# A change to a kernel

A Trainium2 kernel in Tile for eight cores. Each change is traced through the code before it is run; then its result is given, and at the end why.

## The inputs

From the reference program:

~~~python
D_MODEL = 1024
BATCH = 1
SEQ = 512
DEPTH = 2
CHUNK = 64
N_A = DEPTH // 2
N_B = DEPTH - N_A
HGRN_EXPAND = 128
HGRN_HEADS = D_MODEL // 128
HGRN_FDIM = HGRN_HEADS * HGRN_EXPAND
HGRN_VDIM = D_MODEL // HGRN_HEADS
DIFF_HEADS = D_MODEL // 128
DIFF_HEAD_DIM = D_MODEL // DIFF_HEADS // 2
Q_BLOCK = 128
REL_BUCKETS = 32
REL_MAX_DIST = 128
D_FF = 4 * D_MODEL
EPS = 1e-6
NEG_INF = -1e30
kernel_name = "yoco_hgrn2_diffattn_trunk"
_drawn_inputs = setup_float32
def setup_float32(seed: int = 0) -> dict:
    key = jax.random.key(0)
    ks = jax.random.split(key, 24)
    D = D_MODEL
    def w(k, shape, fan_in):
        return jax.random.normal(k, shape, jnp.float32) * fan_in ** -0.5
    def gain(k, shape):
        return 1.0 + 0.05 * jax.random.normal(k, shape, jnp.float32)
    return {
        "x": jax.random.normal(ks[0], (BATCH, SEQ, D), jnp.float32),
        "a_norm_pre": gain(ks[1], (N_A, D)),
        "a_norm_post": gain(ks[2], (N_A, D)),
        "a_w_in": w(ks[3], (N_A, D, 2 * HGRN_FDIM + 2 * D), D),
        "a_lb": 0.1 * jax.random.normal(ks[4], (N_A, HGRN_FDIM), jnp.float32),
        "a_gate_norm": gain(ks[5], (N_A, HGRN_VDIM)),
        "a_w_out": w(ks[6], (N_A, D, D), D),
        "kv_norm": gain(ks[7], (D,)),
        "w_kv": w(ks[8], (D, 2 * D), D),
        "b_norm_pre": gain(ks[9], (N_B, D)),
        "b_norm_post": gain(ks[10], (N_B, D)),
        "b_w_q": w(ks[11], (N_B, D, D), D),
        "b_lambda": 0.1 * jax.random.normal(ks[12], (N_B, 4, DIFF_HEAD_DIM), jnp.float32),
        "b_subln": gain(ks[13], (N_B, 2 * DIFF_HEAD_DIM)),
        "b_w_out": w(ks[14], (N_B, D, D), D),
        "rel_bias": 0.2 * jax.random.normal(ks[15], (REL_BUCKETS, 2 * DIFF_HEADS), jnp.float32),
        "mlp_norm_pre": gain(ks[16], (DEPTH, D)),
        "mlp_norm_post": gain(ks[17], (DEPTH, D)),
        "mlp_w_up": w(ks[18], (DEPTH, D, D_FF), D),
        "mlp_w_down": w(ks[19], (DEPTH, D_FF, D), D_FF),
    }
def setup_float32(seed=0):
    import zlib
    import numpy as np
    out = dict(_drawn_inputs(seed))
    spreads = {}
    factors = {'b_norm_pre': 4.135}
    for name, (base, spread) in spreads.items():
        noise = np.random.default_rng([zlib.crc32(name.encode()), seed]).standard_normal(out[name].shape)
        drawn = base * np.exp(spread * noise) if base else spread * noise
        out[name] = __import__('jax').numpy.asarray(drawn.astype(out[name].dtype))
    for name, factor in factors.items():
        out[name] = (out[name] * factor).astype(out[name].dtype)
    return out
def setup_inputs():
    return {k: jnp.asarray(v).astype(jnp.bfloat16) for k, v in setup_float32(0).items()}
~~~

## The kernel

This version passes the check below.

~~~python
import math
from contextlib import ExitStack
import numpy as np
import ml_dtypes
import concourse.bass as bass
import concourse.tile as tile
from concourse import mybir
BF = mybir.dt.bfloat16
F32 = mybir.dt.float32
U8 = mybir.dt.uint8
ACT = mybir.ActivationFunctionType
ALU = mybir.AluOpType
AX = mybir.AxisListType
ALL8 = ("core_a", "core_b", "hbm")
GROUP = [list(range(8))]
EPS = 1e-6
LAM_INIT = 0.8 - 0.6 * math.exp(-0.3 * 1)
NEG = -1e30
NCH = 4
BPC = 8 // NCH
def input_shard_spec():
    return {
        "x": (None, ALL8, None),
        "b_w_q": (None, None, ALL8),
        "mlp_w_up": (None, None, ALL8),
        "mlp_w_down": (None, ALL8, None),
        "rel_bias": (None, ALL8),
    }
def _level_masks():
    m = np.zeros((128, 7, 64), np.uint8)
    for lv in range(7):
        h = 1 << lv
        for c in range(64):
            blk = c // h
            m[blk * 2 * h: blk * 2 * h + h, lv, c] = 1
    return m.reshape(128, 7 * 64)
def _bucket_onehot():
    r = np.arange(-511, 129)
    half, max_exact = 16, 8
    ret = np.where(r > 0, half, 0)
    n = np.abs(r)
    nf = np.maximum(n, 1).astype(np.float32)
    large = max_exact + (
        np.log(nf / np.float32(max_exact)) / np.float32(math.log(128 / max_exact)) * np.float32(half - max_exact)
    ).astype(np.int32)
    large = np.minimum(large, half - 1)
    b = ret + np.where(n < max_exact, n, large)
    oh = np.zeros((32, 640), np.float32)
    oh[b, np.arange(640)] = 1.0
    return oh.astype(ml_dtypes.bfloat16)
def kernel(tc: tile.TileContext, ins: dict, outs: list) -> None:
    nc = tc.nc
    with ExitStack() as ctx:
        W = ctx.enter_context(tc.sbuf_pool(name="w", bufs=1))
        S = ctx.enter_context(tc.sbuf_pool(name="s", bufs=1))
        R = ctx.enter_context(tc.sbuf_pool(name="r", bufs=2))
        PS = ctx.enter_context(tc.psum_pool(name="ps", bufs=8))
        DR = ctx.enter_context(tc.tile_pool(name="dr", bufs=1, space=bass.MemoryType.DRAM))
        cnt = [0]
        cnt_ag = [0]
        def nm(p):
            cnt[0] += 1
            return f"{p}{cnt[0]}"
        last_exp = [None]
        def nosync(a, b):
            tc.add_manual_dep(a.ins, b.ins.name, mybir.DependencyInfo(mybir.DependencyClass.NoSync, mybir.DependencyReason.DATA), reason="order")
        def psum(shape, dt=F32):
            return PS.tile(shape, dt, name=nm("ps"), tag="mm")
        pid = nc.sync.partition_id()
        xr = S.tile([64, 1024], BF, name="xr", tag="xr")
        nc.sync.dma_start(out=xr[:], in_=ins["x"][0, :, :])
        ident = W.tile([128, 128], BF, name="ident")
        nc.scalar.dma_start(out=ident[:], in_=nc.inline_tensor(np.eye(128, dtype=np.float32).astype(ml_dtypes.bfloat16), name="c_ident")[:, :])
        vr = S.tile([75, 128], BF, name="vr")
        vecs = [
            ("a_norm_pre", 0), ("a_norm_post", 0), ("mlp_norm_pre", 0), ("mlp_norm_post", 0),
            ("kv_norm", None), ("b_norm_pre", 0), ("b_norm_post", 0), ("mlp_norm_pre", 1), ("mlp_norm_post", 1),
        ]
        for i, (n, r) in enumerate(vecs):
            src = ins[n][:] if r is None else ins[n][r, :]
            nc.scalar.dma_start(out=vr[i * 8:(i + 1) * 8, :], in_=src.rearrange("(b p) -> b p", p=128))
        nc.scalar.dma_start(out=vr[72:73, :], in_=ins["a_gate_norm"][0:1, :])
        nc.scalar.dma_start(out=vr[73:74, :], in_=ins["b_subln"][0:1, :])
        nc.scalar.dma_start(out=vr[74:75, :], in_=ins["b_subln"][0:1, :])
        win = {}
        wi_v = ins["a_w_in"][0, :, :].rearrange("(k p) (a c) -> p k a c", p=128, a=4)
        for a in (1, 0, 3, 2):
            t = W.tile([128, 8, 128], BF, name=f"win{a}")
            nc.sync.dma_start(out=t[:], in_=wi_v[:, :, a, bass.ds(pid * 128, 128)])
            win[a] = t
        lmask = W.tile([128, 7, 64], U8, name="lmask")
        nc.sync.dma_start(out=lmask[:], in_=nc.inline_tensor(_level_masks(), name="c_lmask")[:, :].rearrange("p (l c) -> p l c", l=7))
        def load_sq(name, ap, k, c):
            t = W.tile([128, k, c], BF, name=name)
            nc.sync.dma_start(out=t[:], in_=ap.rearrange("(k p) c -> p k c", p=128))
            return t
        wout_a = load_sq("wout_a", ins["a_w_out"][0, :, :], 8, 1024)
        wup = [load_sq("wup0", ins["mlp_w_up"][0, :, :], 8, 512), None]
        wdn = [load_sq("wdn0", ins["mlp_w_down"][0, :, :], 4, 1024), None]
        wqkv = W.tile([128, 8, 3, 128], BF, name="wqkv")
        nc.sync.dma_start(out=wqkv[:, :, 0, :], in_=ins["b_w_q"][0, :, :].rearrange("(k p) c -> p k c", p=128))
        wkv_v = ins["w_kv"][:, :].rearrange("(k p) (a c) -> p k a c", p=128, a=2)
        for a in range(2):
            nc.sync.dma_start(out=wqkv[:, :, 1 + a, :], in_=wkv_v[:, :, a, bass.ds(pid * 128, 128)])
        onehot = W.tile([32, 640], BF, name="onehot")
        nc.sync.dma_start(out=onehot[:], in_=nc.inline_tensor(_bucket_onehot(), name="c_onehot")[:, :])
        relb = W.tile([32, 2], BF, name="relb")
        nc.sync.dma_start(out=relb[:], in_=ins["rel_bias"][:, :])
        lamr = W.tile([1, 4, 64], BF, name="lamr")
        nc.sync.dma_start(out=lamr[:], in_=ins["b_lambda"][:, :, :])
        wout_b = load_sq("wout_b", ins["b_w_out"][0, :, :], 8, 1024)
        wup[1] = load_sq("wup1", ins["mlp_w_up"][1, :, :], 8, 512)
        wdn[1] = load_sq("wdn1", ins["mlp_w_down"][1, :, :], 4, 1024)
        nc.scalar.preload_act_table_set("natural_log_exp_and_others")
        ones1k = W.tile([128, 128], BF, name="ones1k")
        nc.vector.memset(ones1k[:], 1.0 / 1024)
        ones128 = W.tile([128, 128], BF, name="ones128")
        nc.vector.memset(ones128[:], 1.0 / 128)
        ones1 = W.tile([1, 128], F32, name="ones1")
        nc.vector.memset(ones1[:], 1.0)
        pv = psum([128, 75], BF)
        nc.tensor.transpose(pv[:], vr[:], ident[0:75, 0:75])
        gains = W.tile([128, 75], F32, name="gains")
        nc.vector.tensor_copy(gains[:], pv[:])
        def gain(i):
            return gains[:, i * 8:(i + 1) * 8].unsqueeze(2).to_broadcast([128, 8, 64])
        def over_blocks(r):
            return r[:].unsqueeze(1).to_broadcast([128, 8, 64])
        def mean_sq(src):
            sq = R.tile([128, 8, 64], BF, name=nm("sq"), tag="sq")
            nc.scalar.activation(sq[:], src, ACT.Square)
            ms = psum([128, 64])
            for b in range(8):
                nc.tensor.matmul(ms[:], lhsT=ones1k[:], rhs=sq[:, b, :], start=(b == 0), stop=(b == 7))
            return ms
        def rpow(ms, e, name):
            r = R.tile([128, 64], F32, name=nm(name), tag=name)
            ln = R.tile([128, 64], F32, name=nm("ln"), tag="ln")
            nc.scalar.activation(ln[:], ms[:], ACT.Ln, bias=EPS)
            last_exp[0] = nc.scalar.activation(r[:], ln[:], ACT.Exp, scale=e)
            return r
        def all_gather(src, name):
            g = [S.tile([128, BPC, 8, 64], BF, name=f"{name}{c}", tag=f"ag{c}_{cnt_ag[0] % 2}") for c in range(NCH)]
            cnt_ag[0] += 1
            with tc.collective(replica_groups=GROUP, shared_outs=[t[:] for t in g], sems=NCH) as cc:
                incs = [
                    cc.remote_dma_broadcast_einops(
                        g[c][:], src[:, c * BPC:(c + 1) * BPC, :], remote_sem=cc.sems[c], repeat="R p b t -> S p b R t")
                    for c in range(NCH)
                ]
                for c in range(NCH):
                    cc.wait_inc(cc.sems[c], incs[c], acquire=[g[c][:]])
            flat = [t[:].rearrange("p b r t -> p b (r t)") for t in g]
            return lambda k: flat[k // BPC][:, k % BPC, :], lambda k, j: flat[k // BPC][:, k % BPC, j * 128:(j + 1) * 128]
        px = psum([128, 8, 64], BF)
        for b in range(8):
            nc.tensor.transpose(px[:, b, :], xr[:, b * 128:(b + 1) * 128], ident[0:64, 0:64])
        hT = S.tile([128, 8, 64], F32, name="hT0")
        nc.vector.tensor_copy(hT[:], px[:])
        ms = mean_sq(hT[:])
        xw = R.tile([128, 8, 64], F32, name="xw", tag="yw")
        nc.vector.tensor_tensor(xw[:], hT[:], gain(0), ALU.mult)
        r0 = rpow(ms, -0.5, "r0")
        sig_tab = nc.scalar.preload_act_table(ACT.Sigmoid)
        nosync(sig_tab, last_exp[0])
        xn = S.tile([128, 8, 64], BF, name="xn")
        nc.vector.tensor_tensor(xn[:], xw[:], over_blocks(r0), ALU.mult)
        G, Gt = all_gather(xn, "gx")
        pf, pq, pg, pvv = psum([128, 512]), psum([128, 512]), psum([128, 512]), psum([128, 4, 128])
        for k in range(8):
            for a, p in ((1, pf), (0, pq)):
                nc.tensor.matmul(p[:], lhsT=win[a][:, k, :], rhs=G(k), start=(k == 0), stop=(k == 7))
        for k in range(8):
            nc.tensor.matmul(pg[:], lhsT=win[3][:, k, :], rhs=G(k), start=(k == 0), stop=(k == 7))
        for j in range(4):
            for k in range(8):
                nc.tensor.matmul(pvv[:, j, :], lhsT=Gt(k, j), rhs=win[2][:, k, :], start=(k == 0), stop=(k == 7))
        T0 = S.tile([128, 512], F32, name="T0")
        K = S.tile([128, 512], BF, name="K")
        sgq = S.tile([128, 512], BF, name="sgq")
        sgg = S.tile([128, 512], BF, name="sgg")
        with tc.issue_after(sig_tab.ins):
            nc.scalar.activation(T0[:], pf[:], ACT.Sigmoid)
            nc.scalar.activation(K[:], pf[:], ACT.Sigmoid, scale=-1.0)
            nc.scalar.activation(sgq[:], pq[:], ACT.Sigmoid)
            s4 = nc.scalar.activation(sgg[:], pg[:], ACT.Sigmoid)
        ln_tab = nc.scalar.preload_act_table_set("natural_log_exp_and_others")
        nosync(ln_tab, s4)
        q0 = S.tile([128, 512], BF, name="q0")
        nc.vector.tensor_tensor(q0[:], pq[:], sgq[:], ALU.mult)
        Q = S.tile([128, 512], BF, name="Q")
        nc.vector.tensor_tensor(Q[:], q0[:], T0[:], ALU.mult)
        ST = S.tile([128, 512], BF, name="ST")
        pd = psum([128, 512])
        for j in range(4):
            c = slice(j * 128, (j + 1) * 128)
            nc.tensor.matmul(pd[:, c], lhsT=K[:, c], rhs=q0[:, c], start=True, stop=True)
        nc.vector.tensor_tensor(
            ST[:].rearrange("p (j t) -> p j t", j=4), pd[:].rearrange("p (j t) -> p j t", j=4),
            ident[:].unsqueeze(1).to_broadcast([128, 4, 128]), ALU.mult)
        T = T0
        for lv in range(7):
            h = 1 << lv
            n = 256 // h
            p = psum([128, 256])
            for j in range(4):
                rhs = Q[:, j * 128:(j + 1) * 128].rearrange("p (n two h) -> p n two h", two=2, h=h)[:, :, 1, :]
                nc.tensor.matmul(p[:, j * 64:(j + 1) * 64], lhsT=K[:, j * 128:(j + 1) * 128], rhs=rhs, start=True, stop=True)
            Tv = T[:].rearrange("p (n two) -> p n two", two=2)
            Qv = Q[:].rearrange("p (n two h) -> p n two h", two=2, h=h)[:, :, 1, :]
            Kv = K[:].rearrange("p (n two h) -> p n two h", two=2, h=h)[:, :, 0, :]
            nc.vector.tensor_tensor(Qv, Qv, Tv[:, :, 0].unsqueeze(2).to_broadcast([128, n, h]), ALU.mult)
            nc.gpsimd.tensor_tensor(Kv, Kv, Tv[:, :, 1].unsqueeze(2).to_broadcast([128, n, h]), ALU.mult)
            if lv < 7:
                Tn = S.tile([128, n], F32, name=f"T{lv + 1}")
                nc.vector.tensor_tensor(Tn[:], Tv[:, :, 0], Tv[:, :, 1], ALU.mult)
                T = Tn
            dst = ST[:].rearrange("p (n two h) -> p n two h", two=2, h=h)[:, :, 1, :]
            mk = lmask[:, lv, :].unsqueeze(1).to_broadcast([128, 4, 64])
            if lv < 6:
                dd = ST[:].rearrange("p (j n two h) -> p j n two h", j=4, two=2, h=h)[:, :, :, 1, :]
                nc.vector.copy_predicated(
                    dst, mk.rearrange("p j (n h) -> p j n h", h=h) if False else lmask_b(lmask, lv, h),
                    p[:].rearrange("p (n h) -> p n h", h=h))
            else:
                nc.scalar.activation(dst[0:64], p[0:64, :].rearrange("p (n h) -> p n h", h=h), ACT.Copy)
        p7 = psum([128, 2, 128])
        for b in range(2):
            nc.tensor.matmul(p7[:, b, :], lhsT=K[:, b * 256:b * 256 + 128], rhs=Q[:, b * 256 + 128:b * 256 + 256], start=True, stop=True)
        S7 = S.tile([128, 2, 128], BF, name="S7")
        nc.scalar.activation(S7[:], p7[:], ACT.Copy)
        for b in range(2):
            a0, b0 = slice(b * 256, b * 256 + 128), slice(b * 256 + 128, b * 256 + 256)
            nc.vector.tensor_scalar(Q[:, b0], Q[:, b0], T[:, 2 * b:2 * b + 1], None, ALU.mult)
            nc.vector.tensor_scalar(K[:, a0], K[:, a0], T[:, 2 * b + 1:2 * b + 2], None, ALU.mult)
        p8 = psum([128, 2, 256])
        for j in range(2):
            nc.tensor.matmul(p8[:, j, :], lhsT=K[:, j * 128:(j + 1) * 128], rhs=Q[:, 256:512], start=True, stop=True)
        S8 = S.tile([128, 2, 256], BF, name="S8")
        nc.scalar.activation(S8[:], p8[:], ACT.Copy)
        V = S.tile([128, 4, 128], BF, name="V")
        nc.scalar.activation(V[:], pvv[:], ACT.Copy)
        po = psum([128, 512])
        for j in range(4):
            c = slice(j * 128, (j + 1) * 128)
            mms = [(V[:, j, :], ST[:, c])]
            if j % 2:
                mms.append((V[:, j - 1, :], S7[:, j // 2, :]))
            if j >= 2:
                mms += [(V[:, i, :], S8[:, i, (j - 2) * 128:(j - 1) * 128]) for i in range(2)]
            for m, (l, r) in enumerate(mms):
                nc.tensor.matmul(po[:, c], lhsT=l, rhs=r, start=(m == 0), stop=(m == len(mms) - 1))
        def head_norm(po_, other, name):
            sq = R.tile([128, 512], BF, name=nm("hsq"), tag="hsq")
            nc.scalar.activation(sq[:], po_[:], ACT.Square)
            m = psum([128, 512])
            nc.tensor.matmul(m[:], lhsT=ones128[:], rhs=sq[:], start=True, stop=True)
            t = R.tile([128, 512], F32, name=nm("hw"), tag="hw")
            other(t, po_)
            r = R.tile([128, 512], F32, name=nm("hr"), tag="hr")
            nc.scalar.activation(r[:], m[:], ACT.Ln, bias=EPS)
            nc.scalar.activation(r[:], r[:], ACT.Exp, scale=-0.5)
            o = S.tile([128, 8, 64], BF, name=name)
            nc.vector.tensor_tensor(o[:].rearrange("p s t -> p (s t)"), t[:], r[:], ALU.mult)
            return o
        gg = S.tile([128, 512], F32, name="gg")
        nc.vector.scalar_tensor_tensor(gg[:], pg[:], gains[:, 72:73], sgg[:], ALU.mult, ALU.mult)
        oa = head_norm(po, lambda t, p: nc.vector.tensor_tensor(t[:], p[:], gg[:], ALU.mult), "oa")
        def out_proj_and_post(o, wout, hT, g_post, name):
            r_ = S.tile([128, 8, 64], BF, name=name + "x")
            with tc.collective(replica_groups=GROUP, shared_outs=[r_[:]], sems=1) as cc:
                inc = cc.remote_dma_broadcast_einops(r_[:], o[:], remote_sem=cc.sems[0], rearrange="R p S t -> S p R t")
                cc.wait_inc(cc.sems[0], inc, acquire=[r_[:]])
            pm = psum([128, 8, 64])
            for b in range(8):
                for k in range(8):
                    nc.tensor.matmul(pm[:, b, :], lhsT=wout[:, k, b * 128:(b + 1) * 128], rhs=r_[:, k, :], start=(k == 0), stop=(k == 7))
            ms_ = mean_sq(pm[:])
            yw = R.tile([128, 8, 64], F32, name=nm("yw"), tag="yw")
            nc.vector.tensor_tensor(yw[:], pm[:], gain(g_post), ALU.mult)
            rr = rpow(ms_, -0.5, "rr")
            nc.vector.tensor_tensor(yw[:], yw[:], over_blocks(rr), ALU.mult)
            h2 = S.tile([128, 8, 64], F32, name=name + "h")
            nc.vector.tensor_tensor(h2[:], yw[:], hT[:], ALU.add)
            return h2
        def mlp(hT, layer, g_pre, g_post, name):
            hw = S.tile([128, 8, 64], BF, name=name + "hw")
            nc.vector.tensor_tensor(hw[:], hT[:], gain(g_pre), ALU.mult)
            G, _ = all_gather(hw, name + "g")
            ms_ = mean_sq(hT[:])
            r2 = rpow(ms_, -1.0, "r2")
            r4 = rpow(ms_, -2.0, "r4")
            pu = [psum([128, 512]) for _ in range(4)]
            for k in range(8):
                for f in range(4):
                    nc.tensor.matmul(pu[f][:], lhsT=wup[layer][:, k, f * 128:(f + 1) * 128], rhs=G(k), start=(k == 0), stop=(k == 7))
            u2 = []
            for f in range(4):
                u = R.tile([128, 512], BF, name=nm("u"), tag="u")
                nc.scalar.activation(u[:], pu[f][:], ACT.Relu)
                uu = S.tile([128, 512], BF, name=f"{name}u{f}", tag=f"mu{f}")
                nc.vector.tensor_tensor(uu[:], u[:], u[:], ALU.mult)
                u2.append(uu)
            src = [S.tile([128, 8, BPC, 64], BF, name=f"{name}s{c}", tag=f"ms{c}") for c in range(NCH)]
            dst = [S.tile([128, 8, BPC, 64], BF, name=f"{name}d{c}", tag=f"md{c}") for c in range(NCH)]
            for b in range(8):
                p = psum([128, 512])
                for f in range(4):
                    nc.tensor.matmul(p[:], lhsT=wdn[layer][:, f, b * 128:(b + 1) * 128], rhs=u2[f][:], start=(f == 0), stop=(f == 3))
                d = src[b // BPC][:, :, b % BPC, :]
                pr = p[:].rearrange("p (s t) -> p s t", t=64)
                if b % 2:
                    nc.vector.tensor_copy(d, pr)
                else:
                    nc.scalar.activation(d, pr, ACT.Copy)
            with tc.collective(replica_groups=GROUP, shared_outs=[t[:] for t in dst], sems=NCH) as cc:
                incs = [
                    cc.remote_dma_broadcast_einops(dst[c][:], src[c][:], remote_sem=cc.sems[c], rearrange="R p S b t -> S p R b t")
                    for c in range(NCH)
                ]
                for c in range(NCH):
                    cc.wait_inc(cc.sems[c], incs[c], acquire=[dst[c][:]])
            py = psum([128, 8, 64])
            for c in range(NCH):
                for s in range(8):
                    nc.tensor.matmul(py[:, c * BPC:(c + 1) * BPC, :], lhsT=ident[:], rhs=dst[c][:, s, :, :], start=(s == 0), stop=(s == 7))
            my = mean_sq(py[:])
            yw = R.tile([128, 8, 64], F32, name=nm("yw"), tag="yw")
            nc.vector.tensor_tensor(yw[:], py[:], gain(g_post), ALU.mult)
            m4 = R.tile([128, 64], F32, name=nm("m4"), tag="m4")
            nc.vector.tensor_tensor(m4[:], my[:], r4[:], ALU.mult)
            rr = rpow(m4, -0.5, "rr")
            nc.vector.tensor_tensor(rr[:], rr[:], r2[:], ALU.mult)
            nc.vector.tensor_tensor(yw[:], yw[:], over_blocks(rr), ALU.mult)
            h2 = S.tile([128, 8, 64], F32, name=name + "h")
            nc.vector.tensor_tensor(h2[:], yw[:], hT[:], ALU.add)
            return h2
        h1 = out_proj_and_post(oa, wout_a, hT, 1, "opa")
        h2 = mlp(h1, 0, 2, 3, "m0")
        for k in range(8):
            nc.vector.tensor_scalar(wqkv[:, k, 0, :], wqkv[:, k, 0, :], gains[:, 40 + k:41 + k], None, ALU.mult)
            nc.vector.tensor_scalar(wqkv[:, k, 1:3, :], wqkv[:, k, 1:3, :], gains[:, 32 + k:33 + k], None, ALU.mult)
        tv = W.tile([2, 640], BF, name="tv")
        for c0, c1 in ((0, 512), (512, 640)):
            pt = psum([2, c1 - c0])
            nc.tensor.matmul(pt[:], lhsT=relb[:], rhs=onehot[:, c0:c1], start=True, stop=True)
            nc.vector.tensor_copy(tv[:, c0:c1], pt[:])
        tvd = DR.tile([2, 640], BF, name="tvd")
        nc.sync.dma_start(out=tvd[:], in_=tv[:])
        strip = W.tile([128, 2, 512], BF, name="strip")
        rev = bass.AP(tvd[:].tensor, tvd[:].offset, [[1, 128], [640, 2], [1, 512]])
        nc.sync.dma_start(out=strip[:], in_=rev)
        nc.vector.memset(strip[64:128, :, 448:512], NEG)
        flip = W.tile([128, 128], BF, name="flip")
        nc.sync.dma_start(out=flip[:], in_=nc.inline_tensor(np.eye(128, dtype=np.float32)[::-1].copy().astype(ml_dtypes.bfloat16), name="c_flip")[:, :])
        lp = W.tile([1, 2, 64], F32, name="lp")
        lamv = lamr[:].rearrange("o (a b) d -> o a b d", b=2)
        nc.vector.tensor_tensor(lp[:], lamv[:, :, 0, :], lamv[:, :, 1, :], ALU.mult)
        ls = W.tile([1, 2], F32, name="ls")
        nc.vector.reduce_sum(ls[:], lp[:], AX.X)
        le = W.tile([1, 2], F32, name="le")
        nosync(nc.scalar.activation(le[:], ls[:], ACT.Exp), ln_tab)
        nl = W.tile([1, 1], F32, name="nl")
        nc.vector.tensor_tensor(nl[:], le[:, 1:2], le[:, 0:1], ALU.subtract)
        nc.vector.tensor_scalar(nl[:], nl[:], LAM_INIT, None, ALU.subtract)
        pl = psum([128, 1])
        nc.tensor.matmul(pl[:], lhsT=ones1[:], rhs=nl[:], start=True, stop=True)
        nlam = W.tile([128, 1], F32, name="nlam")
        nc.vector.tensor_copy(nlam[:], pl[:])
        subw = W.tile([128, 1], F32, name="subw")
        nc.vector.tensor_scalar(subw[:], gains[:, 73:74], 1.0 - LAM_INIT, None, ALU.mult)
        ms = mean_sq(h2[:])
        rb = rpow(ms, -0.5, "r0")
        hn = S.tile([128, 8, 64], BF, name="hn")
        nc.vector.tensor_tensor(hn[:], h2[:], over_blocks(rb), ALU.mult)
        G, Gt = all_gather(hn, "gb")
        pq, pk, pvv = psum([128, 512]), psum([128, 512]), psum([128, 4, 128])
        for k in range(8):
            for a, p in ((0, pq), (1, pk)):
                nc.tensor.matmul(p[:], lhsT=wqkv[:, k, a, :], rhs=G(k), start=(k == 0), stop=(k == 7))
        for j in range(4):
            for k in range(8):
                nc.tensor.matmul(pvv[:, j, :], lhsT=Gt(k, j), rhs=wqkv[:, k, 2, :], start=(k == 0), stop=(k == 7))
        qT = S.tile([128, 512], BF, name="qT")
        nc.scalar.activation(qT[:], pq[:], ACT.Copy, scale=0.125)
        kT = S.tile([128, 512], BF, name="kT")
        nc.vector.tensor_copy(kT[:], pk[:])
        Vb = S.tile([128, 4, 128], BF, name="Vb")
        nc.scalar.activation(Vb[:], pvv[:], ACT.Copy)
        po = psum([128, 512])
        for i in range(4):
            n = 128 * (i + 1)
            qs = slice(i * 128, (i + 1) * 128)
            P, D = [], []
            for m in range(2):
                hs = slice(m * 64, (m + 1) * 64)
                pl_ = psum([128, n])
                nc.tensor.matmul(pl_[:], lhsT=qT[hs, qs], rhs=kT[hs, 0:n], start=True, stop=False)
                nc.tensor.matmul(pl_[:], lhsT=flip[:], rhs=strip[:, m, 512 - n:512], start=False, stop=True)
                nmx = R.tile([128, 1], F32, name=nm("nmx"), tag="nmx", bufs=4)
                nc.vector.tensor_reduce(nmx[:], pl_[:], AX.X, ALU.max, negate=True)
                pe = S.tile([128, n], BF, name=f"pe{i}{m}")
                l = R.tile([128, 1], F32, name=nm("l"), tag="l", bufs=4)
                nc.scalar.activation(pe[:], pl_[:], ACT.Exp, bias=nmx[:], accum_out=l[:])
                rl = R.tile([128, 1], F32, name=nm("rl"), tag="rl", bufs=4)
                nc.vector.reciprocal(rl[:], l[:])
                if m:
                    nc.vector.tensor_tensor(rl[:], rl[:], nlam[:], ALU.mult)
                dg = R.tile([128, 128], BF, name=nm("dg"), tag="dg", bufs=4)
                nc.vector.tensor_scalar(dg[:], ident[:], rl[:], None, ALU.mult)
                P.append(pe)
                D.append(dg)
            pa = psum([128, i + 1, 128])
            for j in range(i + 1):
                for m in range(2):
                    nc.tensor.matmul(pa[:, j, :], lhsT=P[m][:, j * 128:(j + 1) * 128], rhs=D[m][:], start=(m == 0), stop=(m == 1))
            at = S.tile([128, i + 1, 128], BF, name=f"at{i}")
            nc.vector.tensor_copy(at[:], pa[:])
            for j in range(i + 1):
                nc.tensor.matmul(po[:, qs], lhsT=Vb[:, j, :], rhs=at[:, j, :], start=(j == 0), stop=(j == i))
        ob = head_norm(po, lambda t, p: nc.vector.tensor_scalar(t[:], p[:], subw[:], None, ALU.mult), "ob")
        h3 = out_proj_and_post(ob, wout_b, h2, 6, "opb")
        h4 = mlp(h3, 1, 7, 8, "m1")
        hb = S.tile([128, 8, 64], BF, name="hb")
        nc.vector.tensor_copy(hb[:], h4[:])
        pz = psum([64, 8, 128], BF)
        for b in range(8):
            nc.tensor.transpose(pz[:, b, :], hb[:, b, :], ident[:])
        oz = S.tile([64, 1024], BF, name="oz", tag="xr")
        nc.vector.tensor_copy(oz[:], pz[:].rearrange("t b d -> t (b d)"))
        oall = S.tile([64, 8, 1024], BF, name="oall")
        with tc.collective(replica_groups=GROUP, shared_outs=[oall[:]], sems=1) as cc:
            inc = cc.remote_dma_broadcast_einops(oall[:], oz[:], remote_sem=cc.sems[0], repeat="R t d -> S t R d")
            cc.wait_inc(cc.sems[0], inc, acquire=[oall[:]])
        nc.sync.dma_start(out=outs[0][0, :, :].rearrange("(r t) d -> t r d", t=64), in_=oall[:])
def lmask_b(lmask, lv, h):
    a = lmask[:, lv, :]
    return bass.AP(a.tensor, a.offset, [list(a.ap[0]), [0, 4], [1, 64]])
~~~

## The check

Each version is built for the chip and then run in the instruction-level simulator with its race detector on. The run must end, and the outputs must be finite and agree with the reference within bounds. A version can fail by a data race, a semaphore race, a deadlock, NaN or inf, wrong values, a read of memory that it has not written, or a refusal by the build. The simulator fills memory that was never written with NaN and refuses most reads of bytes that still belong to an earlier tile. Tile gives a tile its slot at its first write; tiles of one tag take their slots in the order in which the code first writes them, while other ready work may be reordered; a deadlock over slots is found when the kernel is built.

## Change 1, to the kernel above

~~~diff
--- before.py
+++ after.py
@@ -66,51 +66,61 @@
             tc.add_manual_dep(a.ins, b.ins.name, mybir.DependencyInfo(mybir.DependencyClass.NoSync, mybir.DependencyReason.DATA), reason="order")
         def psum(shape, dt=F32):
             return PS.tile(shape, dt, name=nm("ps"), tag="mm")
-        pid = nc.sync.partition_id()
         xr = S.tile([64, 1024], BF, name="xr", tag="xr")
         nc.sync.dma_start(out=xr[:], in_=ins["x"][0, :, :])
         ident = W.tile([128, 128], BF, name="ident")
         nc.scalar.dma_start(out=ident[:], in_=nc.inline_tensor(np.eye(128, dtype=np.float32).astype(ml_dtypes.bfloat16), name="c_ident")[:, :])
-        vr = S.tile([75, 128], BF, name="vr")
-        vecs = [
-            ("a_norm_pre", 0), ("a_norm_post", 0), ("mlp_norm_pre", 0), ("mlp_norm_post", 0),
-            ("kv_norm", None), ("b_norm_pre", 0), ("b_norm_post", 0), ("mlp_norm_pre", 1), ("mlp_norm_post", 1),
-        ]
-        for i, (n, r) in enumerate(vecs):
-            src = ins[n][:] if r is None else ins[n][r, :]
-            nc.scalar.dma_start(out=vr[i * 8:(i + 1) * 8, :], in_=src.rearrange("(b p) -> b p", p=128))
-        nc.scalar.dma_start(out=vr[72:73, :], in_=ins["a_gate_norm"][0:1, :])
-        nc.scalar.dma_start(out=vr[73:74, :], in_=ins["b_subln"][0:1, :])
-        nc.scalar.dma_start(out=vr[74:75, :], in_=ins["b_subln"][0:1, :])
+        pid = nc.sync.partition_id()
+        vr0 = S.tile([8, 128], BF, name="vr0")
+        nc.scalar.dma_start(out=vr0[:], in_=ins["a_norm_pre"][0, :].rearrange("(b p) -> b p", p=128))
         win = {}
         wi_v = ins["a_w_in"][0, :, :].rearrange("(k p) (a c) -> p k a c", p=128, a=4)
-        for a in (1, 0, 3, 2):
+        def load_win(a):
             t = W.tile([128, 8, 128], BF, name=f"win{a}")
-            nc.sync.dma_start(out=t[:], in_=wi_v[:, :, a, bass.ds(pid * 128, 128)])
             win[a] = t
+            return lambda: nc.sync.dma_start(out=t[:], in_=wi_v[:, :, a, bass.ds(pid * 128, 128)])
+        def after(t, evt):
+            nc.vector.tensor_copy(t, evt)
+        load_win(1)()
+        load_win(0)()
+        win_late = [load_win(2), load_win(3)]
+        vr = S.tile([67, 128], BF, name="vr")
+        vecs = [
+            ("a_norm_post", 0, 1), ("mlp_norm_pre", None, 2), ("mlp_norm_post", None, 2),
+            ("kv_norm", None, 1), ("b_norm_pre", 0, 1), ("b_norm_post", 0, 1),
+        ]
         lmask = W.tile([128, 7, 64], U8, name="lmask")
-        nc.sync.dma_start(out=lmask[:], in_=nc.inline_tensor(_level_masks(), name="c_lmask")[:, :].rearrange("p (l c) -> p l c", l=7))
-        def load_sq(name, ap, k, c):
-            t = W.tile([128, k, c], BF, name=name)
+        def load_vecs():
+            nc.sync.dma_start(out=lmask[:], in_=nc.inline_tensor(_level_masks(), name="c_lmask")[:, :].rearrange("p (l c) -> p l c", l=7))
+            o = 0
+            for n, r, m in vecs:
+                src = ins[n][r, :] if r is not None else (ins[n][:] if m == 1 else ins[n][:, :].flatten())
+                nc.sync.dma_start(out=vr[o:o + 8 * m, :], in_=src.rearrange("(b p) -> b p", p=128))
+                o += 8 * m
+            nc.sync.dma_start(out=vr[64:65, :], in_=ins["a_gate_norm"][0:1, :])
+            nc.sync.dma_start(out=vr[65:66, :], in_=ins["b_subln"][0:1, :])
+            nc.sync.dma_start(out=vr[66:67, :], in_=ins["b_subln"][0:1, :])
+        def square(name, k, c):
+            return W.tile([128, k, c], BF, name=name)
+        def load_sq(t, ap):
             nc.sync.dma_start(out=t[:], in_=ap.rearrange("(k p) c -> p k c", p=128))
-            return t
-        wout_a = load_sq("wout_a", ins["a_w_out"][0, :, :], 8, 1024)
-        wup = [load_sq("wup0", ins["mlp_w_up"][0, :, :], 8, 512), None]
-        wdn = [load_sq("wdn0", ins["mlp_w_down"][0, :, :], 4, 1024), None]
+        wout_a, wout_b = square("wout_a", 8, 1024), square("wout_b", 8, 1024)
+        wup = [square(f"wup{l}", 8, 512) for l in range(2)]
+        wdn = [square(f"wdn{l}", 4, 1024) for l in range(2)]
         wqkv = W.tile([128, 8, 3, 128], BF, name="wqkv")
-        nc.sync.dma_start(out=wqkv[:, :, 0, :], in_=ins["b_w_q"][0, :, :].rearrange("(k p) c -> p k c", p=128))
         wkv_v = ins["w_kv"][:, :].rearrange("(k p) (a c) -> p k a c", p=128, a=2)
-        for a in range(2):
-            nc.sync.dma_start(out=wqkv[:, :, 1 + a, :], in_=wkv_v[:, :, a, bass.ds(pid * 128, 128)])
         onehot = W.tile([32, 640], BF, name="onehot")
-        nc.sync.dma_start(out=onehot[:], in_=nc.inline_tensor(_bucket_onehot(), name="c_onehot")[:, :])
         relb = W.tile([32, 2], BF, name="relb")
-        nc.sync.dma_start(out=relb[:], in_=ins["rel_bias"][:, :])
         lamr = W.tile([1, 4, 64], BF, name="lamr")
-        nc.sync.dma_start(out=lamr[:], in_=ins["b_lambda"][:, :, :])
-        wout_b = load_sq("wout_b", ins["b_w_out"][0, :, :], 8, 1024)
-        wup[1] = load_sq("wup1", ins["mlp_w_up"][1, :, :], 8, 512)
-        wdn[1] = load_sq("wdn1", ins["mlp_w_down"][1, :, :], 4, 1024)
+        flip = W.tile([128, 128], BF, name="flip")
+        def load_attn():
+            nc.sync.dma_start(out=onehot[:], in_=nc.inline_tensor(_bucket_onehot(), name="c_onehot")[:, :])
+            nc.sync.dma_start(out=relb[:], in_=ins["rel_bias"][:, :])
+            nc.sync.dma_start(out=lamr[:], in_=ins["b_lambda"][:, :, :])
+            nc.sync.dma_start(out=flip[:], in_=nc.inline_tensor(np.eye(128, dtype=np.float32)[::-1].copy().astype(ml_dtypes.bfloat16), name="c_flip")[:, :])
+            nc.sync.dma_start(out=wqkv[:, :, 0, :], in_=ins["b_w_q"][0, :, :].rearrange("(k p) c -> p k c", p=128))
+            for a in range(2):
+                nc.sync.dma_start(out=wqkv[:, :, 1 + a, :], in_=wkv_v[:, :, a, bass.ds(pid * 128, 128)])
         nc.scalar.preload_act_table_set("natural_log_exp_and_others")
         ones1k = W.tile([128, 128], BF, name="ones1k")
         nc.vector.memset(ones1k[:], 1.0 / 1024)
@@ -118,21 +128,27 @@
         nc.vector.memset(ones128[:], 1.0 / 128)
         ones1 = W.tile([1, 128], F32, name="ones1")
         nc.vector.memset(ones1[:], 1.0)
-        pv = psum([128, 75], BF)
-        nc.tensor.transpose(pv[:], vr[:], ident[0:75, 0:75])
-        gains = W.tile([128, 75], F32, name="gains")
-        nc.vector.tensor_copy(gains[:], pv[:])
+        pv0 = psum([128, 8], BF)
+        nc.tensor.transpose(pv0[:], vr0[:], ident[0:8, 0:8])
+        gain0 = W.tile([128, 8], F32, name="gain0")
+        nc.vector.tensor_copy(gain0[:], pv0[:])
+        gains = W.tile([128, 67], F32, name="gains")
+        G_APOST, G_PRE, G_POST, G_KV, G_BPRE, G_BPOST, G_GATE, G_SUB = 0, (8, 16), (24, 32), 40, 48, 56, 64, 65
         def gain(i):
-            return gains[:, i * 8:(i + 1) * 8].unsqueeze(2).to_broadcast([128, 8, 64])
+            return gains[:, i:i + 8].unsqueeze(2).to_broadcast([128, 8, 64])
         def over_blocks(r):
             return r[:].unsqueeze(1).to_broadcast([128, 8, 64])
         def mean_sq(src):
             sq = R.tile([128, 8, 64], BF, name=nm("sq"), tag="sq")
-            nc.scalar.activation(sq[:], src, ACT.Square)
             ms = psum([128, 64])
-            for b in range(8):
-                nc.tensor.matmul(ms[:], lhsT=ones1k[:], rhs=sq[:, b, :], start=(b == 0), stop=(b == 7))
+            for hf in range(2):
+                nc.scalar.activation(sq[:, 4 * hf:4 * hf + 4, :], src[:, 4 * hf:4 * hf + 4, :], ACT.Square)
+                for b in range(4 * hf, 4 * hf + 4):
+                    nc.tensor.matmul(ms[:], lhsT=ones1k[:], rhs=sq[:, b, :], start=(b == 0), stop=(b == 7))
             return ms
+        def warm(n, rhs):
+            for _ in range(n):
+                nc.tensor.matmul(psum([128, 512])[:], lhsT=ones1k[:], rhs=rhs, start=True, stop=True)
         def rpow(ms, e, name):
             r = R.tile([128, 64], F32, name=nm(name), tag=name)
             ln = R.tile([128, 64], F32, name=nm("ln"), tag="ln")
@@ -152,20 +168,42 @@
                     cc.wait_inc(cc.sems[c], incs[c], acquire=[g[c][:]])
             flat = [t[:].rearrange("p b r t -> p b (r t)") for t in g]
             return lambda k: flat[k // BPC][:, k % BPC, :], lambda k, j: flat[k // BPC][:, k % BPC, j * 128:(j + 1) * 128]
-        px = psum([128, 8, 64], BF)
-        for b in range(8):
-            nc.tensor.transpose(px[:, b, :], xr[:, b * 128:(b + 1) * 128], ident[0:64, 0:64])
-        hT = S.tile([128, 8, 64], F32, name="hT0")
-        nc.vector.tensor_copy(hT[:], px[:])
-        ms = mean_sq(hT[:])
-        xw = R.tile([128, 8, 64], F32, name="xw", tag="yw")
-        nc.vector.tensor_tensor(xw[:], hT[:], gain(0), ALU.mult)
-        r0 = rpow(ms, -0.5, "r0")
+        xsq = R.tile([64, 1024], BF, name="xsq", tag="hw")
+        xss = W.tile([64, 2], F32, name="xss")
+        nc.scalar.activation(xsq[:, 0:512], xr[:, 0:512], ACT.Square, accum_out=xss[:, 0:1])
+        nc.vector.tensor_tensor(xsq[:, 512:1024], xr[:, 512:1024], xr[:, 512:1024], ALU.mult)
+        nc.vector.reduce_sum(xss[:, 1:2], xsq[:, 512:1024], AX.X)
+        xs = W.tile([64, 1], F32, name="xs")
+        nc.vector.tensor_tensor(xs[:], xss[:, 0:1], xss[:, 1:2], ALU.add)
+        nc.scalar.activation(xs[:], xs[:], ACT.Ln, bias=EPS, scale=1.0 / 1024)
+        xsr = W.tile([64, 1], F32, name="xsr")
+        last_exp[0] = nc.scalar.activation(xsr[:], xs[:], ACT.Exp, scale=-0.5)
         sig_tab = nc.scalar.preload_act_table(ACT.Sigmoid)
         nosync(sig_tab, last_exp[0])
+        dr_ = W.tile([64, 64], BF, name="xdiag")
+        dlo = W.tile([64, 64], BF, name="xdiaglo")
+        nc.vector.tensor_scalar(dr_[:], ident[0:64, 0:64], xsr[:], None, ALU.mult)
+        nc.vector.scalar_tensor_tensor(dlo[:], ident[0:64, 0:64], xsr[:], dr_[:], ALU.mult, ALU.subtract)
+        px = psum([128, 8, 64])
         xn = S.tile([128, 8, 64], BF, name="xn")
-        nc.vector.tensor_tensor(xn[:], xw[:], over_blocks(r0), ALU.mult)
+        for b in range(8):
+            nc.tensor.matmul(px[:, b, :], lhsT=xr[:, b * 128:(b + 1) * 128], rhs=dr_[:], start=True, stop=False)
+            nc.tensor.matmul(px[:, b, :], lhsT=xr[:, b * 128:(b + 1) * 128], rhs=dlo[:], start=False, stop=True)
+            if b % 2:
+                nc.vector.tensor_tensor(xn[:, b - 1:b + 1, :], px[:, b - 1:b + 1, :], gain0[:, b - 1:b + 1].unsqueeze(2).to_broadcast([128, 2, 64]), ALU.mult)
         G, Gt = all_gather(xn, "gx")
+        for a, ld in zip((2, 3), win_late):
+            after(win[a][0:1, 0, 0:1], xn[0:1, 7, 0:1])
+            ld()
+        load_vecs()
+        load_sq(wout_a, ins["a_w_out"][0, :, :])
+        load_sq(wup[0], ins["mlp_w_up"][0, :, :])
+        load_sq(wdn[0], ins["mlp_w_down"][0, :, :])
+        pxt = psum([128, 8, 64], BF)
+        for b in range(8):
+            nc.tensor.transpose(pxt[:, b, :], xr[:, b * 128:(b + 1) * 128], ident[0:64, 0:64])
+        hT = S.tile([128, 8, 64], F32, name="hT0")
+        nc.scalar.activation(hT[:], pxt[:], ACT.Copy)
         pf, pq, pg, pvv = psum([128, 512]), psum([128, 512]), psum([128, 512]), psum([128, 4, 128])
         for k in range(8):
             for a, p in ((1, pf), (0, pq)):
@@ -186,6 +224,9 @@
             s4 = nc.scalar.activation(sgg[:], pg[:], ACT.Sigmoid)
         ln_tab = nc.scalar.preload_act_table_set("natural_log_exp_and_others")
         nosync(ln_tab, s4)
+        pv = psum([128, 67], BF)
+        nc.tensor.transpose(pv[:], vr[:], ident[0:67, 0:67])
+        nc.scalar.activation(gains[:], pv[:], ACT.Copy)
         q0 = S.tile([128, 512], BF, name="q0")
         nc.vector.tensor_tensor(q0[:], pq[:], sgq[:], ALU.mult)
         Q = S.tile([128, 512], BF, name="Q")
@@ -250,22 +291,28 @@
                 mms += [(V[:, i, :], S8[:, i, (j - 2) * 128:(j - 1) * 128]) for i in range(2)]
             for m, (l, r) in enumerate(mms):
                 nc.tensor.matmul(po[:, c], lhsT=l, rhs=r, start=(m == 0), stop=(m == len(mms) - 1))
-        def head_norm(po_, other, name):
-            sq = R.tile([128, 512], BF, name=nm("hsq"), tag="hsq")
-            nc.scalar.activation(sq[:], po_[:], ACT.Square)
-            m = psum([128, 512])
+        def head_norm(o, po_, cs, other):
+            n = cs.stop - cs.start
+            sq = R.tile([128, n], BF, name=nm("hsq"), tag="hsq")
+            nc.scalar.activation(sq[:], po_[:, cs], ACT.Square)
+            m = psum([128, n])
             nc.tensor.matmul(m[:], lhsT=ones128[:], rhs=sq[:], start=True, stop=True)
-            t = R.tile([128, 512], F32, name=nm("hw"), tag="hw")
-            other(t, po_)
-            r = R.tile([128, 512], F32, name=nm("hr"), tag="hr")
+            t = R.tile([128, n], F32, name=nm("hw"), tag="hw")
+            other(t[:], po_[:, cs], cs)
+            r = R.tile([128, n], F32, name=nm("hr"), tag="hr")
             nc.scalar.activation(r[:], m[:], ACT.Ln, bias=EPS)
             nc.scalar.activation(r[:], r[:], ACT.Exp, scale=-0.5)
-            o = S.tile([128, 8, 64], BF, name=name)
-            nc.vector.tensor_tensor(o[:].rearrange("p s t -> p (s t)"), t[:], r[:], ALU.mult)
-            return o
+            nc.vector.tensor_tensor(o[:].rearrange("p s t -> p (s t)")[:, cs], t[:], r[:], ALU.mult)
         gg = S.tile([128, 512], F32, name="gg")
-        nc.vector.scalar_tensor_tensor(gg[:], pg[:], gains[:, 72:73], sgg[:], ALU.mult, ALU.mult)
-        oa = head_norm(po, lambda t, p: nc.vector.tensor_tensor(t[:], p[:], gg[:], ALU.mult), "oa")
+        nc.vector.scalar_tensor_tensor(gg[:], pg[:], gains[:, G_GATE:G_GATE + 1], sgg[:], ALU.mult, ALU.mult)
+        oa = S.tile([128, 8, 64], BF, name="oa")
+        for cs in (slice(0, 256), slice(256, 512)):
+            head_norm(oa, po, cs, lambda t, p, c: nc.vector.tensor_tensor(t, p, gg[:, c], ALU.mult))
+        after(wqkv[0:1, 0, :, 0:1], oa[0:1, 0:3, 0:1])
+        after(onehot[0:1, 0:1], oa[0:1, 7, 0:1])
+        load_attn()
+        for k in range(8):
+            nc.scalar.activation(wup[0][:, k, :], wup[0][:, k, :], ACT.Copy, scale=gains[:, G_PRE[0] + k:G_PRE[0] + k + 1])
         def out_proj_and_post(o, wout, hT, g_post, name):
             r_ = S.tile([128, 8, 64], BF, name=name + "x")
             with tc.collective(replica_groups=GROUP, shared_outs=[r_[:]], sems=1) as cc:
@@ -275,17 +322,28 @@
             for b in range(8):
                 for k in range(8):
                     nc.tensor.matmul(pm[:, b, :], lhsT=wout[:, k, b * 128:(b + 1) * 128], rhs=r_[:, k, :], start=(k == 0), stop=(k == 7))
+            return post(pm, g_post, hT, name)
+        def post(pm, g_post, hT, name, r4=None, r2=None, warmers=(0, 0)):
             ms_ = mean_sq(pm[:])
             yw = R.tile([128, 8, 64], F32, name=nm("yw"), tag="yw")
-            nc.vector.tensor_tensor(yw[:], pm[:], gain(g_post), ALU.mult)
+            for hf in range(2):
+                nc.vector.tensor_tensor(yw[:, 4 * hf:4 * hf + 4, :], pm[:, 4 * hf:4 * hf + 4, :], gain(g_post)[:, 4 * hf:4 * hf + 4, :], ALU.mult)
+            if r4 is not None:
+                m4 = R.tile([128, 64], F32, name=nm("m4"), tag="m4")
+                nc.vector.tensor_tensor(m4[:], ms_[:], r4[:], ALU.mult)
+                ms_ = m4
             rr = rpow(ms_, -0.5, "rr")
-            nc.vector.tensor_tensor(yw[:], yw[:], over_blocks(rr), ALU.mult)
+            if r2 is not None:
+                nc.vector.tensor_tensor(rr[:], rr[:], r2[:], ALU.mult)
+            hb = S.tile([128, 8, 64], BF, name=name + "b")
+            for c in range(4):
+                k = slice(2 * c, 2 * c + 2)
+                nc.vector.tensor_tensor(yw[:, k, :], yw[:, k, :], rr[:].unsqueeze(1).to_broadcast([128, 2, 64]), ALU.mult)
+                nc.vector.tensor_tensor(hb[:, k, :], yw[:, k, :], hT[:, k, :], ALU.add)
             h2 = S.tile([128, 8, 64], F32, name=name + "h")
             nc.vector.tensor_tensor(h2[:], yw[:], hT[:], ALU.add)
-            return h2
-        def mlp(hT, layer, g_pre, g_post, name):
-            hw = S.tile([128, 8, 64], BF, name=name + "hw")
-            nc.vector.tensor_tensor(hw[:], hT[:], gain(g_pre), ALU.mult)
+            return hb, h2
+        def mlp(hw, hT, layer, g_post, name):
             G, _ = all_gather(hw, name + "g")
             ms_ = mean_sq(hT[:])
             r2 = rpow(ms_, -1.0, "r2")
@@ -324,22 +382,17 @@
             for c in range(NCH):
                 for s in range(8):
                     nc.tensor.matmul(py[:, c * BPC:(c + 1) * BPC, :], lhsT=ident[:], rhs=dst[c][:, s, :, :], start=(s == 0), stop=(s == 7))
-            my = mean_sq(py[:])
-            yw = R.tile([128, 8, 64], F32, name=nm("yw"), tag="yw")
-            nc.vector.tensor_tensor(yw[:], py[:], gain(g_post), ALU.mult)
-            m4 = R.tile([128, 64], F32, name=nm("m4"), tag="m4")
-            nc.vector.tensor_tensor(m4[:], my[:], r4[:], ALU.mult)
-            rr = rpow(m4, -0.5, "rr")
-            nc.vector.tensor_tensor(rr[:], rr[:], r2[:], ALU.mult)
-            nc.vector.tensor_tensor(yw[:], yw[:], over_blocks(rr), ALU.mult)
-            h2 = S.tile([128, 8, 64], F32, name=name + "h")
-            nc.vector.tensor_tensor(h2[:], yw[:], hT[:], ALU.add)
-            return h2
-        h1 = out_proj_and_post(oa, wout_a, hT, 1, "opa")
-        h2 = mlp(h1, 0, 2, 3, "m0")
+            return post(py, g_post, hT, name, r4, r2)
+        hb1, h1 = out_proj_and_post(oa, wout_a, hT, G_APOST, "opa")
+        after(wout_b[0:1, 0, 0:1], hb1[0:1, 7, 0:1])
+        load_sq(wout_b, ins["b_w_out"][0, :, :])
+        load_sq(wup[1], ins["mlp_w_up"][1, :, :])
+        load_sq(wdn[1], ins["mlp_w_down"][1, :, :])
+        hb2, h2 = mlp(hb1, h1, 0, G_POST[0], "m0")
         for k in range(8):
-            nc.vector.tensor_scalar(wqkv[:, k, 0, :], wqkv[:, k, 0, :], gains[:, 40 + k:41 + k], None, ALU.mult)
-            nc.vector.tensor_scalar(wqkv[:, k, 1:3, :], wqkv[:, k, 1:3, :], gains[:, 32 + k:33 + k], None, ALU.mult)
+            nc.vector.tensor_scalar(wqkv[:, k, 0, :], wqkv[:, k, 0, :], gains[:, G_BPRE + k:G_BPRE + k + 1], None, ALU.mult)
+            nc.vector.tensor_scalar(wqkv[:, k, 1:3, :], wqkv[:, k, 1:3, :], gains[:, G_KV + k:G_KV + k + 1], None, ALU.mult)
+            nc.vector.tensor_scalar(wup[1][:, k, :], wup[1][:, k, :], gains[:, G_PRE[1] + k:G_PRE[1] + k + 1], None, ALU.mult)
         tv = W.tile([2, 640], BF, name="tv")
         for c0, c1 in ((0, 512), (512, 640)):
             pt = psum([2, c1 - c0])
@@ -351,8 +404,6 @@
         rev = bass.AP(tvd[:].tensor, tvd[:].offset, [[1, 128], [640, 2], [1, 512]])
         nc.sync.dma_start(out=strip[:], in_=rev)
         nc.vector.memset(strip[64:128, :, 448:512], NEG)
-        flip = W.tile([128, 128], BF, name="flip")
-        nc.sync.dma_start(out=flip[:], in_=nc.inline_tensor(np.eye(128, dtype=np.float32)[::-1].copy().astype(ml_dtypes.bfloat16), name="c_flip")[:, :])
         lp = W.tile([1, 2, 64], F32, name="lp")
         lamv = lamr[:].rearrange("o (a b) d -> o a b d", b=2)
         nc.vector.tensor_tensor(lp[:], lamv[:, :, 0, :], lamv[:, :, 1, :], ALU.mult)
@@ -368,7 +419,7 @@
         nlam = W.tile([128, 1], F32, name="nlam")
         nc.vector.tensor_copy(nlam[:], pl[:])
         subw = W.tile([128, 1], F32, name="subw")
-        nc.vector.tensor_scalar(subw[:], gains[:, 73:74], 1.0 - LAM_INIT, None, ALU.mult)
+        nc.vector.tensor_scalar(subw[:], gains[:, G_SUB:G_SUB + 1], 1.0 - LAM_INIT, None, ALU.mult)
         ms = mean_sq(h2[:])
         rb = rpow(ms, -0.5, "r0")
         hn = S.tile([128, 8, 64], BF, name="hn")
@@ -388,41 +439,59 @@
         Vb = S.tile([128, 4, 128], BF, name="Vb")
         nc.scalar.activation(Vb[:], pvv[:], ACT.Copy)
         po = psum([128, 512])
-        for i in range(4):
+        lg, nm_, pe_, l_ = {}, {}, {}, {}
+        order = (3, 2, 1, 0)
+        for i in order:
             n = 128 * (i + 1)
             qs = slice(i * 128, (i + 1) * 128)
-            P, D = [], []
+            if n > 256:
+                lg[i] = [psum([128, n])[:] for _ in range(2)]
+            else:
+                both = psum([128, 2, n])
+                lg[i] = [both[:, m, :] for m in range(2)]
             for m in range(2):
                 hs = slice(m * 64, (m + 1) * 64)
-                pl_ = psum([128, n])
-                nc.tensor.matmul(pl_[:], lhsT=qT[hs, qs], rhs=kT[hs, 0:n], start=True, stop=False)
-                nc.tensor.matmul(pl_[:], lhsT=flip[:], rhs=strip[:, m, 512 - n:512], start=False, stop=True)
-                nmx = R.tile([128, 1], F32, name=nm("nmx"), tag="nmx", bufs=4)
-                nc.vector.tensor_reduce(nmx[:], pl_[:], AX.X, ALU.max, negate=True)
-                pe = S.tile([128, n], BF, name=f"pe{i}{m}")
-                l = R.tile([128, 1], F32, name=nm("l"), tag="l", bufs=4)
-                nc.scalar.activation(pe[:], pl_[:], ACT.Exp, bias=nmx[:], accum_out=l[:])
-                rl = R.tile([128, 1], F32, name=nm("rl"), tag="rl", bufs=4)
-                nc.vector.reciprocal(rl[:], l[:])
+                nc.tensor.matmul(lg[i][m], lhsT=qT[hs, qs], rhs=kT[hs, 0:n], start=True, stop=False)
+                nc.tensor.matmul(lg[i][m], lhsT=flip[:], rhs=strip[:, m, 512 - n:512], start=False, stop=True)
+            nmx = S.tile([128, 2], F32, name=f"nmx{i}")
+            if n > 256:
+                for m in range(2):
+                    nc.vector.tensor_reduce(nmx[:, m:m + 1], lg[i][m], AX.X, ALU.max, negate=True)
+            else:
+                nc.vector.tensor_reduce(nmx[:], both[:], AX.X, ALU.max, negate=True)
+            pe = S.tile([128, 2, n], BF, name=f"pe{i}")
+            l = S.tile([128, 2], F32, name=f"l{i}")
+            for m in range(2):
+                nc.scalar.activation(pe[:, m, :], lg[i][m], ACT.Exp, bias=nmx[:, m:m + 1], accum_out=l[:, m:m + 1])
+            pe_[i], l_[i] = pe, l
+        ob = S.tile([128, 8, 64], BF, name="ob")
+        for i in order:
+            qs = slice(i * 128, (i + 1) * 128)
+            rl = S.tile([128, 2], F32, name=f"rl{i}")
+            nc.vector.reciprocal(rl[:], l_[i][:])
+            D = []
+            for m in range(2):
+                dg = S.tile([128, 128], BF, name=f"dg{i}{m}")
                 if m:
-                    nc.vector.tensor_tensor(rl[:], rl[:], nlam[:], ALU.mult)
-                dg = R.tile([128, 128], BF, name=nm("dg"), tag="dg", bufs=4)
-                nc.vector.tensor_scalar(dg[:], ident[:], rl[:], None, ALU.mult)
-                P.append(pe)
+                    nc.vector.tensor_scalar(dg[:], ident[:], rl[:, 1:2], nlam[:], ALU.mult, ALU.mult)
+                else:
+                    nc.vector.tensor_scalar(dg[:], ident[:], rl[:, 0:1], None, ALU.mult)
                 D.append(dg)
             pa = psum([128, i + 1, 128])
             for j in range(i + 1):
                 for m in range(2):
-                    nc.tensor.matmul(pa[:, j, :], lhsT=P[m][:, j * 128:(j + 1) * 128], rhs=D[m][:], start=(m == 0), stop=(m == 1))
+                    nc.tensor.matmul(pa[:, j, :], lhsT=pe_[i][:, m, j * 128:(j + 1) * 128], rhs=D[m][:], start=(m == 0), stop=(m == 1))
             at = S.tile([128, i + 1, 128], BF, name=f"at{i}")
-            nc.vector.tensor_copy(at[:], pa[:])
+            if i % 2:
+                nc.vector.tensor_copy(at[:], pa[:])
+            else:
+                nc.scalar.activation(at[:], pa[:], ACT.Copy)
             for j in range(i + 1):
                 nc.tensor.matmul(po[:, qs], lhsT=Vb[:, j, :], rhs=at[:, j, :], start=(j == 0), stop=(j == i))
-        ob = head_norm(po, lambda t, p: nc.vector.tensor_scalar(t[:], p[:], subw[:], None, ALU.mult), "ob")
-        h3 = out_proj_and_post(ob, wout_b, h2, 6, "opb")
-        h4 = mlp(h3, 1, 7, 8, "m1")
-        hb = S.tile([128, 8, 64], BF, name="hb")
-        nc.vector.tensor_copy(hb[:], h4[:])
+            if i in (2, 0):
+                head_norm(ob, po, slice(i * 128, i * 128 + 256), lambda t, p, c: nc.vector.tensor_scalar(t, p, subw[:], None, ALU.mult))
+        hb3, h3 = out_proj_and_post(ob, wout_b, h2, G_BPOST, "opb")
+        hb, _ = mlp(hb3, h3, 1, G_POST[1], "m1")
         pz = psum([64, 8, 128], BF)
         for b in range(8):
             nc.tensor.transpose(pz[:, b, :], hb[:, b, :], ident[:])
~~~

### Trace

1. Hunks in order.
   - The setup loads are reordered. `vr` is split into `vr0` [8,128] and `vr` [67,128]; `win[2]`, `win[3]`, the vectors, the square weights and the attention constants move into closures, some gated by `after(...)`.
   - `gains` becomes `gain0` [128,8] and `gains` [128,67] with new column names. `mean_sq` runs in two halves. `warm` is defined.
   - The first norm is done in row layout: `xsq` (tag `hw`), `xss`, `xs`, `xsr`, `xdiag`, `xdiaglo`. `px` becomes fp32, and `pxt` feeds `hT`.
   - The `pv` transpose moves behind the sigmoids. `head_norm` works on column slices.
   - `wup[0]` and `wup[1]` absorb the MLP gains in place. `post` returns `hb` and `h2`.
   - `flip` moves into `load_attn`.
   - Attention splits into two loops over `order = (3, 2, 1, 0)`. The last block uses `hb` from `post`.

2. Gain rows. In `load_vecs`, `o` runs 0 (a_norm_post), 8 (mlp_norm_pre, 16 rows), 24 (mlp_norm_post, 16 rows), 40 (kv), 48 (b_norm_pre) and 56 (b_norm_post), ending at 64. Rows 64, 65 and 66 follow. The constants `0, (8, 16), (24, 32), 40, 48, 56, 64, 65` agree. All 67 rows are written before `transpose(pv[:], vr[:], ...)`. `ins[n][:, :].flatten()` gives 2048 elements, hence 16 rows of 128. The builder's own code for `flatten` is not printed, so it stays a small build risk.

3. Odd transposes. `pv` has 67 two-byte columns. The Trainium skill's PSUM page says an odd count zeroes the half-word after the last element. That half-word is outside the tile but inside its bank-sized slot, so no live value is hit. `pv0` has 8 columns.

4. Gated loads. `after(win[a][0:1, 0, 0:1], xn[0:1, 7, 0:1])` writes one element [1,1], then `ld()` overwrites the whole tile. Is the copy ordered against the DMA? Both write the same tile, and Tile tracks write-after-write, so the DMA waits. For `wqkv[0:1, 0, :, 0:1]` the shape is [1,3,1], as is `oa[0:1, 0:3, 0:1]`; each of the three slabs is then overwritten by its own DMA. `onehot` and `wout_b` use [1,1] pairs. The tiles `relb`, `lamr`, `flip`, `wup[1]` and `wdn[1]`, which have no gate, each have a DMA in code order ahead of their first reader. Could the sync queue block a collective? The gates wait for local `xn`, `oa` and `hb1`, none of which needs a DMA queued later. No cycle.

5. First norm. `xss[:, 0:1]` comes from the ACT accumulator over columns 0..511, and `xss[:, 1:2]` from `reduce_sum` over 512..1023. `xs` is then Ln(sum/1024 + EPS), and `xsr` is its Exp at -0.5. `dr_` is the bf16 diagonal and `dlo` its remainder, so the two matmuls nearly restore an fp32 factor. `xr` [64,128] as lhsT with [64,64] gives [128,64]. `xsq` is 2048 bytes in the `hw` slots, and later `hw` tiles are 1024 bytes. They share safely because the tag takes its maximum.

6. `px` is 8·64·4 = 2048 bytes, one bank. For b=0 the start and accumulate finish before b=1 starts; the start for b=1 clears bits, not data. After b=1 VectorE reads blocks 0..1, and b=2 then writes the same bank. A collision? Tile serialises two engines on one bank of one tile, and the same holds through b=7. `xn` multiplies by `gain0[:, b - 1:b + 1]`, which is written before.

7. Tables. `sig_tab` is ordered behind the new `last_exp`, the Exp writing `xsr`. ACT work placed between the tables is `hT` Copy, which every set holds. The later Ln and Exp depend on data from the sigmoids, as does `gains` for `gg`. `le` keeps its edge to `ln_tab`.

8. `mean_sq`: hf=0 squares blocks 0..3 and issues b=0 (start) to 3; hf=1 squares 4..7 and ends with b=7 (stop). The accumulator is one tile. All eight slices are written before use.

9. MLP algebra. The old `hw` was h times the gain; now `hb` is h and each weight row k·128+p is multiplied by `gains[:, G_PRE[l] + k]`. `wup[0]` is scaled once on ACT after its DMA, `wup[1]` once on VectorE. `r2` and `r4` still use the mean square of h. In `post`, `m4 = ms_ * r4`, then `rr * r2`, as in the removed block. `hb` is filled in slices 0:2 through 6:8 before the gather. `m1h` is written and never read, which is harmless. Names `opab`, `m0b`, `opbb`, `m1b` are distinct.

10. `head_norm` slices. For `oa`, 0..255 and 256..511 fill all of `oa`. `gg[:, c]` follows the slice. For `ob`, i=2 handles 256..511 after i=3 and 2 have written `po`, and i=0 handles 0..255 after i=1 and 0. Does i=1's start damage columns still being read? It clears only bits, and the bank dependency orders the write after the reads.

11. Logits. i=3: two tiles of 2048 bytes; i=2: two of 1536; i=1: `both` is 2·256·4 = 2048; i=0: 1024. In `both`, m=0 issues start then stop before m=1 starts, so no open group is cleared. Can the K=64 matmuls, rows 0–63 and 64–127, overlap in the bank? The flip matmul, 128 rows deep, lies between them on every trip, in queue order in one tile; the TensorE page says matmuls start and complete in program order. It uses both row groups, so the two never adjoin.

12. PSUM slots. First writes go: lg3 twice, lg2 twice, lg1, lg0, pa3, po, which is eight. The earlier `pq`, `pk`, `pvv` are freed by the `qT`, `kT`, `Vb` copies. pa2 takes a slot of lg3, freed after its max and exps, which need only first-loop work. In the front part, `pg` and `pvv` are held long; six slots remain, each freed by a consumer that waits on nothing later. For its operands `pv` waits only for `vr` and `ident`. No slot cycle.

13. Softmax indices. `nmx` [128,2] is either two columns or one reduction over the last axis of `both`. `l` columns follow m. `tensor_scalar(dg, ident, rl[:, 1:2], nlam[:], mult, mult)` has two fp32 scalars, as the VectorE rule for a shared dtype demands. `pe_[i][:, m, j*128...]` stays within n. `oz` reuses tag `xr` only after the `pxt` transposes have read it.

14. Space. `hb` tiles add 4 KiB while the `hw` and old `hb` tiles leave 3 KiB; `pe` is unchanged in total. Growth is small.

15. Weighing. No certain fault was found. The riskiest new access is the shared bank `both`, closed by the flip matmul and start/stop order between the two heads; next are the gated DMA overwrites, closed by Tile's write-after-write tracking. A builder refusal of `flatten` or of the ACT Copy with a column scale remains possible. The forecast is a pass.

Verdict before the run: it passes the check (chance of passing: 82 in 100).

### Result

The version failed with a data race.

~~~text
concourse.bass_interp.WorkerRaceCondition: Worker process crashed during simulation: 1 (exit code 1), 2 (exit code 1), 3 (exit code 1), 4 (exit code 1), 5 (exit code 1), 6 (exit code 1), 7 (exit code 1), 8 (exit code 1)
Worker 1 raised bass_rust.PsumBankConflict: PSUM bank conflict (core 0): PE WRITE(ps78_936) and the earlier PE WRITE(ps78_936) both use PSUM bank 7, partitions 0-31, and nothing orders them: the earlier instruction is PE instruction #763 and engine PE is only synchronized with PE instructions through #681. PSUM collision: two Tensor Engine matmuls from different row tiles (stationary operands at SBUF partitions 0 and 64, tiling mode 64x128) write the same PSUM bank quadrant (partitions 0-127 and 0-127) without ordering. The PE array runs different row tiles of one tiling mode concurrently; on  [cut]
Prior Instruction I-937 :  PE Matmult out=[dt.float32@ps78_936_set:[[512, 128], [1, 256]]] in=[dt.bfloat16@kT_905_set:[[512, 64], [1, 256]], dt.bfloat16@qT_903_set+128:[[512, 64], [1, 128]]] start_tensor_calc=True stop_tensor_calc=False tile_size=(64, 128) tile_position=(0, 0) ldweights=False  layer=timed_kernel
Current Instruction I-939 :  PE Matmult out=[dt.float32@ps78_936_set+256:[[512, 128], [1, 256]]] in=[dt.bfloat16@kT_905_set+32768:[[512, 64], [1, 256]], dt.bfloat16@qT_903_set+32896:[[512, 64], [1, 128]]] start_tensor_calc=True stop_tensor_calc=False tile_size=(64, 128) tile_position=(64, 0) ldweights=False  layer=timed_kernel
Prior Instruction Traceback:
File "kernel.py", line 454, in kernel
nc.tensor.matmul(lg[i][m], lhsT=qT[hs, qs], rhs=kT[hs, 0:n], start=True, stop=False)
~~~

## Trying a fix

The message names two writes of `ps78_936`: I-937 at element 0 from operands at partition 0, and I-939 at +256 from partition 64, each 256 columns wide. That is i=1, m=0 and m=1, in `both = psum([128, 2, n])`. Mode 64x128 makes `hs` select row tiles (0, 0) and (64, 0), and both write bank 7. Step 11 relied on the flip matmul between them, but the report counts PE as synchronized only through #681, before #763, so queue order does not separate row tiles. The message is cut after "on". The i=0 trip repeats the slip. The change introduced it by sharing `both`. A repair can put the two heads in different banks; one `psum` tile per head does so, as for n > 256, without a new wait. The reduction over `both` must split accordingly.

~~~diff
--- before.py
+++ after.py
@@ -445,9 +445,5 @@
             n = 128 * (i + 1)
             qs = slice(i * 128, (i + 1) * 128)
-            if n > 256:
-                lg[i] = [psum([128, n])[:] for _ in range(2)]
-            else:
-                both = psum([128, 2, n])
-                lg[i] = [both[:, m, :] for m in range(2)]
+            lg[i] = [psum([128, n])[:] for _ in range(2)]
             for m in range(2):
                 hs = slice(m * 64, (m + 1) * 64)
@@ -455,9 +451,6 @@
                 nc.tensor.matmul(lg[i][m], lhsT=flip[:], rhs=strip[:, m, 512 - n:512], start=False, stop=True)
             nmx = S.tile([128, 2], F32, name=f"nmx{i}")
-            if n > 256:
-                for m in range(2):
-                    nc.vector.tensor_reduce(nmx[:, m:m + 1], lg[i][m], AX.X, ALU.max, negate=True)
-            else:
-                nc.vector.tensor_reduce(nmx[:], both[:], AX.X, ALU.max, negate=True)
+            for m in range(2):
+                nc.vector.tensor_reduce(nmx[:, m:m + 1], lg[i][m], AX.X, ALU.max, negate=True)
             pe = S.tile([128, 2, n], BF, name=f"pe{i}")
             l = S.tile([128, 2], F32, name=f"l{i}")
~~~

Each head of i=1 and i=0 now writes its own bank, so no two row tiles meet in one. The first loop uses 2·4 = 8 PSUM tiles, exactly the pool. `pa` for i=3 and then `po` take slots of released logits, whose maxima and exponentials wait on nothing in the second loop, so no slot cycle arises. SBUF use is unchanged. What remains is a later fault that this stop hid, in the output projection, the last MLP or the final gather. Chance of passing: 88 in 100.

The patched version passed the check.

The run confirms that one bank per head clears the report and that no later fault stood behind it; the patched version was not run on a chip. The patch cures the fault. It gives up the shared tile and its single reduction for i=1 and i=0. "without a new wait" is false of slots: eight logit tiles now fill the pool, so `pa` for i=3 and `po` wait for released ones.

## Why change 1 failed

The rule stands in the message and the Trainium skill's PSUM page: different row tiles may not write one bank at the same time, and software must prevent it. Between two TensorE writes to a bank of one tile, with no other engine's access to that bank between them, Tile adds nothing beyond queue order. Before the change, each head's `pl_ = psum([128, n])` had its own bank. Whether a chip would be harmed is not settled by this run: the skill reports measured errors for row tiles of one mode that write one bank and quadrant, while here a 128-row matmul stands between the two.

The trace in hindsight. Step 11 went wrong. It asked the right question about rows 0–63 and 64–127, then closed it with "The flip matmul, 128 rows deep, lies between them on every trip". The cited statement that matmuls start and complete in order stands beside measured row tiles that run concurrently, so it does not say that one finishes before the next begins.

The lines `hs = slice(m * 64, (m + 1) * 64)` and `both[:, m, :]` with the 2048 bytes that step 11 counted showed two row tiles in one bank.

Step 15 named `both` as the riskiest access but repeated the same closure. Step 7 is wrong that `gains` depends on data from the sigmoids: its Copy waits for `pv`, which needs only `vr` and `ident`. This is harmless, since every table set holds Copy.

To carry over. When a change merges PSUM tiles, check the start partition of every stationary operand that writes the shared bank: writers at partitions 0 and 64 are different row tiles, and a full-height matmul between them on the same queue did not satisfy the checker.
